# A change to a kernel

A Trainium2 kernel in raw Bass. Each change is traced through the code before it is run; then its result is given, and at the end why.

## The inputs

From the reference program:

~~~python
D_MODEL = 1024
BATCH = 1
SEQ = 256
DEPTH = 1
A_HEADS = 8
A_HEAD_DIM = 64
A_WIDTH = A_HEADS * A_HEAD_DIM
MOBA_BLOCK = 256
MOBA_TOPK = 3
MOBA_Q_CHUNK = 32
REL_BUCKETS = 32
REL_MAX_DIST = 128
B_HEADS = 8
B_HEAD_DIM = 64
B_WIDTH = B_HEADS * B_HEAD_DIM
DECAY_LORA = 64
AAA_LORA = 64
GATE_LORA = 160
GN_EPS = 64e-5
COL_A = 3 * A_WIDTH
COL_B = 3 * B_WIDTH + DECAY_LORA + AAA_LORA + GATE_LORA
COL_G = 2 * D_MODEL
TOTAL_IN = COL_A + COL_B + COL_G
PEER_HEADS = 8
PEER_NKEYS = 128
PEER_EXPERTS = PEER_NKEYS * PEER_NKEYS
PEER_TOPK = 16
PEER_QDIM = 256
PEER_HALF = PEER_QDIM // 2
PEER_CHUNK = 128
RMS_EPS = 1e-6
NEG = -1e30
kernel_name = 'moba_rwkv7_peer_hybrid'
_drawn_inputs = setup_inputs
def setup_inputs(seed: int = 0) -> dict:
    key = jax.random.key(seed)
    ks = jax.random.split(key, 26)
    f32 = jnp.float32
    L = DEPTH
    def nrm(k, shape, scale):
        return jax.random.normal(k, shape, f32) * scale
    ratio = jnp.arange(B_WIDTH, dtype=f32) / (B_WIDTH - 1)
    return {
        'x': nrm(ks[0], (BATCH, SEQ, D_MODEL), 1.0),
        'norm1_g': 1.0 + nrm(ks[1], (L, D_MODEL), 0.02),
        'w_in': nrm(ks[2], (L, D_MODEL, TOTAL_IN), D_MODEL ** -0.5),
        'rwkv_mu': jax.random.uniform(ks[3], (L, COL_B), f32),
        'w0': (-6.5 + 5.0 * ratio ** 0.85)[None, :] + nrm(ks[4], (L, B_WIDTH), 0.1),
        'w_lora_up': nrm(ks[5], (L, DECAY_LORA, B_WIDTH), 0.1),
        'a0': nrm(ks[6], (L, B_WIDTH), 0.1),
        'a_lora_up': nrm(ks[7], (L, AAA_LORA, B_WIDTH), AAA_LORA ** -0.5),
        'g_lora_up': nrm(ks[8], (L, GATE_LORA, B_WIDTH), GATE_LORA ** -0.5),
        'k_k': 0.85 + nrm(ks[9], (L, B_WIDTH), 0.05),
        'k_a': 1.0 + nrm(ks[10], (L, B_WIDTH), 0.05),
        'r_k': nrm(ks[11], (L, B_HEADS, B_HEAD_DIM), 0.1),
        'lnx_g': 1.0 + nrm(ks[12], (L, B_WIDTH), 0.02),
        'lnx_b': nrm(ks[13], (L, B_WIDTH), 0.02),
        'w_proj_a': nrm(ks[14], (L, A_WIDTH, D_MODEL), A_WIDTH ** -0.5),
        'w_proj_b': nrm(ks[15], (L, B_WIDTH, D_MODEL), B_WIDTH ** -0.5),
        'w_out': nrm(ks[16], (L, D_MODEL, D_MODEL), D_MODEL ** -0.5),
        'norm2_g': 1.0 + nrm(ks[17], (L, D_MODEL), 0.02),
        'peer_wq': nrm(ks[18], (L, D_MODEL, PEER_HEADS * PEER_QDIM), D_MODEL ** -0.5),
        'peer_subkeys': nrm(ks[19], (L, PEER_HEADS, 2, PEER_NKEYS, PEER_HALF), PEER_HALF ** -0.5),
        'peer_u': nrm(ks[20], (L, PEER_EXPERTS, D_MODEL), D_MODEL ** -0.5),
        'peer_v': nrm(ks[21], (L, PEER_EXPERTS, D_MODEL), 0.5),
        'rel_bias': nrm(ks[22], (A_HEADS, REL_BUCKETS), 0.5),
        'normf_g': 1.0 + nrm(ks[23], (D_MODEL,), 0.02),
    }
def setup_inputs(seed=0):
    import zlib
    import numpy as np
    out = dict(_drawn_inputs(seed))
    spreads = {}
    factors = {'lnx_g': 2.976, 'lnx_b': 2.873, 'normf_g': 2.902}
    for name, (base, spread) in spreads.items():
        noise = np.random.default_rng([zlib.crc32(name.encode()), seed]).standard_normal(out[name].shape)
        drawn = base * np.exp(spread * noise) if base else spread * noise
        out[name] = jnp.asarray(drawn.astype(out[name].dtype))
    for name, factor in factors.items():
        out[name] = (out[name] * factor).astype(out[name].dtype)
    return out
~~~

## The kernel

This version passes the check below. Parts that the changes do not touch are left out, as marked.

~~~python
import math
from contextlib import ExitStack
import concourse.bass as bass
from concourse import mybir
F32 = mybir.dt.float32
F32R = mybir.dt.float32r
F16 = mybir.dt.float16
U32 = mybir.dt.uint32
ALU = mybir.AluOpType
ACT = mybir.ActivationFunctionType
AX_X = mybir.AxisListType.X
P = 128
T = 256
NT = T // P
D = 1024
KT = D // P
HEADS = 8
HD = 64
W = HEADS * HD
CT = W // P
LORA = 64
GLORA = 160
NMIX = 15
NB_GATE = 16
MIX_AT = [0, 1, 2, 3, 4, 5, 6, 7, 8, 9, 11, 13, 15, 16, 17]
GATE_AT = [10, 12, 14] + list(range(30, 43))
U_QKV = 18
ACT_IN = 2 * CT + NB_GATE
U_PROJ = NMIX + ACT_IN + CT
LO_FIRST = 1
PLAIN_UNITS = 6
NKEYS = 128
TOPK = 16
LO_QUERY = 3
RMS_EPS = 1e-6
GN_EPS = 64e-5
NEG = -1e30
LOWEST = -3.0e38
RAW = 4
HALF = NKEYS // 2
PICKS_AT = 12
GATE_UNIT = 2.0 ** 14
V_N1, V_N2 = 0, 8
V_W0, V_A0, V_KK, V_KA, V_RK, V_LG, V_LB = 16, 20, 24, 28, 32, 36, 40
V_MU = 44
NVEC = V_MU + NMIX
V_KEEP = NVEC
C_ID, C_CEN, C_BLK, C_IOTA, C_M4, C_NM1, C_LV = 0, 128, 256, 384, 512, 1280, 1536
LEVELS = [2, 4, 8, 16, 32, 64]
NCONST = C_LV + 128 * len(LEVELS)
def block_program(nc, x_t, w_in, w_proj, w_out, w_q, u_t, v_t, vecs, gain_row, lora_wa, lora_g, rel_bias_t, bucket_onehot,
                  consts, subkeys_t, out):
    with ExitStack() as ctx:
        def sb(name, shape, dt=F32):
            return ctx.enter_context(nc.sbuf_tensor(name, shape, dt))
        def sem(name):
            return ctx.enter_context(nc.semaphore(name))
        arena_at = -(-nc.sbuf_base // 32) * 32
        arena = sb("arena", [P, P * T])
        xT = sb("xT", [P, KT, T])
        xh = sb("xh", [P, KT, T], F32R)
        xl = sb("xl", [P, KT, T], F32R)
# ... lines 63 to 80 left out
        small = sb("small", [P, 96])
# ... lines 82 to 84 left out
        PS = ctx.enter_context(nc.psum_tensor("PS", [P, 8, 512], F32))
        bias_dram = nc.dram_tensor("bias_rows", [HEADS, 512], F32, kind="Internal").ap()
# ... lines 87 to 94 left out
        def area(a, n, *shape):
            v = arena[:, a:a + n]
            if len(shape) == 2:
                return v.rearrange("p (a b) -> p a b", b=shape[1])
            if len(shape) == 3:
                return v.rearrange("p (a b c) -> p a b c", b=shape[1], c=shape[2])
            return v
        early_gates = nc.alloc_sbuf_tensor_at("early_gates", [P, 4, T], F32, offset=early_at)
        late_gates = area(0, 6 * T, 6, T)
        def gate(m):
            if m < 4:
                return early_gates[:, m, :]
            if m < 7:
                return con[:, (C_M4 + T, C_M4 + 2 * T, C_NM1)[m - 4]:][:, 0:T]
            return area(3072 + T * (m - 7), T) if m < 10 else late_gates[:, m - 10, :]
        oh = nc.alloc_sbuf_tensor_at("oh", [P, KT, T], F32R, offset=arena_at + 4 * 4096)
        ol = nc.alloc_sbuf_tensor_at("ol", [P, KT, T], F32R, offset=arena_at + 4 * 6144)
        R0 = 8192
        ones, x_rms, x_root_sb = i1T[:, 0:P], gT[:], i2T[:]
        warm = nc.alloc_sbuf_tensor_at("warm", [P, T], F32R, offset=early_at + 12 * T)
        uh = nc.alloc_sbuf_tensor_at("uh", [P, KT, T], F32R, offset=arena_at + 4 * (R0 + 4096))
        ul = nc.alloc_sbuf_tensor_at("ul", [P, KT, T], F32R, offset=arena_at + 4 * (R0 + 6144))
        sq = area(R0 + 10240, 2048, KT, T)
        xn = area(R0 + 15360, 2048, KT, T)
        normed = (sq, xn)
        qA, kA = area(3072, 1024, CT, T), area(4096, 1024, CT, T)
        Sb = area(0, 3072, HEADS, 384)
        vtokA = area(5120, 1024, NT, W)
        PT2 = area(7168, 1024, HEADS, P)
        PT01 = hot[:].rearrange("p a b c d -> p (a b c d)").rearrange("p (h k) -> p h k", h=HEADS)
        mixw, mixg = area(R0 + 21504, 256, 1, T), area(R0 + 21760, 512, 2, T)
        kB, vB, rB = area(R0 + 16384, 1024, CT, T), area(R0 + 17408, 1024, CT, T), area(R0 + 18432, 1024, CT, T)
        mix = [mixw[:, 0, :]] + [kB[:, c, :] for c in range(CT)] + [mixg[:, c, :] for c in range(2)]
        mix += [rB[:, c, :] for c in range(CT)] + [vB[:, c, :] for c in range(CT)]
        rowsb = area(R0 + 1024, 512)
        relb = area(R0 + 1536, 8)
        lwa = area(R0 + 22528, 512)
# ... lines 132 to 134 left out
        def slot(n):
            return area(R0 + 1024 * n, 1024, CT, T)
        gB, bonus, bh, kh, vtok = slot(0), slot(1), slot(4), slot(5), area(R0 + 6144, 1024, NT, W)
        KR = area(R0 + 2048, 2048, CT, 2, T)
# ... lines 139 to 141 left out
        Lz = area(R0 + 10240, CT * 257, CT, 257)
# ... lines 143 to 145 left out
        grow = PS[:, 4:6, :].rearrange("p b (c t) -> p (b c) t", c=2)
# ... lines 147 to 151 left out
        WT = area(R0 + 18432, 1024, 8, P)
        VT = [area(R0 + 19456, 1024, 8, P), area(R0 + 20480, 1024, 8, P)]
# ... lines 154 to 156 left out
        ST = area(R0 + 24064, 512, 2, CT, HD)
# ... lines 158 to 163 left out
        S = area(22528, 4096, 2, 16, P)
# ... lines 165 to 176 left out
        def query_reversed(a):
            return a.rearrange("p (n t) -> p n t", t=P)[:, :, ::-1]
        def crossing(a, n):
            if n == HD:
                return a[:, :, HD:P]
            return a.rearrange("p a (j b) -> p (a j) b", b=4 * n)[:, :, n:3 * n]
        def staying(a, n):
            if n == HD:
                return a[:, :, 0:HD]
            return a.rearrange("p a (j k n) -> p (a j) k n", k=4, n=n)[:, :, 0::3, :]
        def pairs(q):
            return slice(2 * q, 2 * q + 2)
        def turn(a):
            return a.rearrange("p c (n t) -> p c n t", t=P)
        def columns(a, m):
            return a[..., ::-1] if chunk_head(m)[1] else a
        def bcast4(a):
            return con[:, a:a + P].unsqueeze(1).to_broadcast([P, 4, P])
# ... lines 195 to 210 left out
        sq_made, ss_made, rms_ps, scaled = sem("sq_made"), sem("ss_made"), sem("rms_spread"), sem("scaled")
        xh_made, xl_dve, xl_pool = sem("xh_made"), sem("xl_made_by_vector"), sem("xl_made_by_gpsimd")
# ... lines 213 to 225 left out
        mid_made, e_made, kk_sq, g_lor_ps = sem("mid_made"), sem("e_made"), sem("kk_sq"), sem("lora_g_ps")
# ... lines 227 to 253 left out
        U_OUT = U_PROJ + KT
        U_Q = U_OUT + KT
        U_U = U_Q + 2 * HEADS
        U_V = U_U + NKEYS
        def unit_bank(g):
            if g in MIX_AT:
                return MIX_AT.index(g) % 3
            if g == 30:
                return 5
            return g % 2 if g >= U_QKV else 3
        def copied(g):
            return 2 + g + 1 - len([u for u in MIX_AT + list(range(26, 30)) if u <= g])
        block = ctx.enter_context(nc.Block())
        @block.sync
        def _(sp):
            def load(src, j):
                sp.dma_start(raw[:, j, :], src).then_inc(landed[j], 16)
            for q in (0, 2, 3):
                sp.dma_start(xT[:, 2 * q:2 * q + 2, :], x_t[:, 2 * q:2 * q + 2, :]).then_inc(x_in[q], 16)
            for j in range(RAW):
                load(w_in[j], j)
# ... lines 275 to 323 left out
        def _(pe):
            mm = nc.tensor.matmul
            LO_POOL_IN = U_Q - LO_FIRST + LO_QUERY
            LO_DVE_Q = LO_FIRST - LO_QUERY - U_Q
            LO_DVE_V = LO_FIRST + 2 * HEADS - LO_QUERY - (U_V + 2)
            LO_POOL_V = LO_POOL_IN + NKEYS
            def splits_ready(g, lo_sem, lo_count):
                pe.wait_ge(hi_made, g + 1)
                pe.wait_ge(lo_sem, lo_count)
            def product(ps, s, mh, ml, k0=0, k1=KT, tile_ready=None):
                for k in range(k0, k1):
                    if tile_ready:
                        tile_ready(k)
                    c = slice(P * k, P * k + P)
                    mm(ps, hi[:, s, c], mh[:, k, :], start=(k == k0), stop=False)
                    mm(ps, hi[:, s, c], ml[:, k, :], start=False, stop=False)
                    last = mm(ps, lo[:, s, c], mh[:, k, :], start=False, stop=(k == k1 - 1))
                return last
            def spread_rms(bank):
                pe.wait_ge(root_made, 1)
                for t in range(NT):
                    last = mm(PS[:, bank, P * t:P * t + P], rms[:, t:t + 1].to_broadcast([P, P]), ident, start=True,
                              stop=True)
                last.then_inc(rms_ps, 1)
            def low_part_made(n):
                def wait(k):
                    if n == 0:
                        pe.wait_ge(xl_dve, k + 1)
                    elif k < XL_POOL:
                        pe.wait_ge(xl_pool, k + 1)
                    else:
                        pe.wait_ge(xl_dve, KT + k - XL_POOL + 1)
                return wait
            pe.sem_inc(act_evac, 2)
# ... lines 358 to 385 left out
            def in_unit(g, tile_ready=None):
                splits_ready(g, lo_pool, g + 1 - LO_FIRST)
                before = [p for p in range(g) if unit_bank(p) == unit_bank(g) and p not in range(26, 30)]
                if before and before[-1] in MIX_AT:
                    pe.wait_ge(mix_made, MIX_AT.index(before[-1]) + 1)
                elif before:
                    pe.wait_ge(act_evac, copied(before[-1]))
                if g < PLAIN_UNITS:
                    product(PS[:, unit_bank(g), 0:T], g % 4, uh, ul).then_inc(unit_done, 1)
                else:
                    product(PS[:, unit_bank(g), 0:T], g % 4, xh, xl, tile_ready=tile_ready).then_inc(unit_done, 1)
            def units(*gs):
                for g in gs:
                    in_unit(g)
            pe.wait_ge(lora_in, 80)
            pe.wait_ge(dve_step, REL_ROW)
            mm(PS[0:8, 3, :], relb[0:33, 0:8], bonehot[0:33, :], start=True, stop=True).then_inc(rows_ps, 1)
            units(3, 4)
            pe.wait_ge(lor_act, 1)
            pe.wait_ge(rows_sb, 1)
            for c in range(CT):
                col, o = slice(P * c, P * c + P), slice(T * (c % 2), T * (c % 2) + T)
                b = 3 + 2 * (c // 2)
                mm(PS[:, b, o], lwa[0:LORA, col], mixw[0:LORA, 0, :], start=True, stop=True)
                last = mm(PS[:, b + 1, o], lwa[LORA:P, col], mixw[LORA:P, 0, :], start=True, stop=True)
                if c % 2:
                    last.then_inc(lor_ps, 1)
            units(5)
            in_unit(6, low_part_made(0))
            def head_sums(banks, src, done):
                for c in range(CT):
                    last = mm(PS[:, banks[c // 2], T * (c % 2):T * (c % 2) + T], blk, src[:, c, :], start=True,
                              stop=True)
                    if c % 2:
                        last.then_inc(done, 1)
# ... lines 421 to 483 left out
            def flip(q):
                for i in range(2):
                    last = nc.tensor.transpose(PS[:, q, P * i:P * i + P], WT[:, 2 * q + i, :], ident)
                last.then_inc(flip_ps, 1)
# ... lines 488 to 512 left out
            def p_turned(*heads):
                pe.wait_ge(vA_sb, 2)
                for h in heads:
                    pe.wait_ge(p_made, 2 * h + 2)
                    if h >= 2:
                        pe.wait_ge(pt_sb, 2 * (h - 1))
                    for n in range(3):
                        last = nc.tensor.transpose(PS[:, 6 + h % 2, P * n:P * n + P], Sb[:, h, P * n:P * n + P], ident)
                    last.then_inc(pt_ps, 1)
# ... lines 522 to 591 left out
            for g in range(U_OUT, U_Q):
# ... lines 593 to 598 left out
                product(PS[:, OUT_BANKS[k % 4], 0:T], g % 4, xh, xl,
                        tile_ready=(lambda k: pe.wait_ge(y_made, k + 1)) if k == 0 else None).then_inc(unit_done, 1)
            def query_unit(i, j, tile_ready=None, first=False):
                if first and j == 0:
                    splits_ready(U_Q, lo_dve, LO_FIRST + 1)
                elif first:
                    splits_ready(U_Q + j, lo_pool, U_Q - LO_FIRST + j)
                else:
                    splits_ready(4 * i + (U_Q + j), lo_dve, 4 * i + (U_Q + j + 1 + LO_DVE_Q))
                pe.wait_ge(act_evac, 4 * i + (ACT_IN + j + 1))
                product(PS[:, j % 2, 0:T], (U_Q + j) % 4, oh, ol, tile_ready=tile_ready).then_inc(unit_done, 1)
# ... lines 610 to 635 left out
            def expert_unit(i, j, tile_ready=None):
                splits_ready(4 * i + (U_U + j), lo_pool, 4 * i + (LO_POOL_IN + j + 1))
                product(PS[:, U_BANKS[j], 0:T], (U_U + j) % 4, xh, xl, tile_ready=tile_ready).then_inc(unit_done, 1)
            def gated_unit(i, j):
                n = 4 * i + (j - HALF)
                expert_unit(i, j)
                pe.wait_ge(hot_made, n + 1)
                pe.wait_ge(low_made, n + 1)
                pe.wait_ge(gates_used, n + 1)
                for k in range(4):
                    o = PS[:, 2 + j % 2, P * k:P * k + P]
                    mm(o, oh1[:, j % 2, k, :], oh2[:, j % 2, k, :], start=True, stop=False)
                    last = mm(o, oh1_low[:, j % 2, k, :], oh2[:, j % 2, k, :], start=False, stop=True)
                last.then_inc(hot_ps, 1)
# ... lines 650 to 678 left out
            def residual(n):
                for b in (2 * n, 2 * n + 1):
                    for k in range(4):
                        mm(PS[:, b, P * k:P * k + P], xT[:, 4 * (b % 2) + k, P * n:P * n + P], ident, start=(k == 0),
                           stop=False, skip_group_check=True)
            def accumulate(j, b, last=False):
                w, o = (U_V + j) % 4, PS[:, b, :]
                t = slice(P * (b // 2), P * (b // 2) + P)
                c = slice(512 * (b % 2), 512 * (b % 2) + 512)
                mm(o, gh[:, j, t], hi[:, w, c], start=False, stop=False, skip_group_check=True)
                mm(o, gl[:, j, t], hi[:, w, c], start=False, stop=False, skip_group_check=True)
                return mm(o, gh[:, j, t], lo[:, w, c], start=False, stop=last, skip_group_check=True)
            def operands_ready(i, j):
                splits_ready(4 * i + (U_V + j), lo_dve, 4 * i + (U_V + j + 1 + LO_DVE_V))
                pe.wait_ge(gh_made, 4 * i + (j + 1))
                pe.wait_ge(gl_made, 4 * i + (j + 1))
            def whole_unit(i, j):
                operands_ready(i, j)
                for b in range(4):
                    last = accumulate(j, b)
                last.then_inc(unit_done, 1)
# ... lines 700 to 728 left out
        @block.scalar
        def _(act):
            def make_hi(G, j):
                act.wait_ge(landed[j], 16 * G + 16)
                nc.scalar.copy(hi[:, j, :], raw[:, j, :]).then_inc(hi_made, 1)
            def hi_ahead(base, i, j):
                make_hi(i + (base + j + 2) // 4, (base + j + 2) % 4)
            def rms_root():
                act.wait_ge(inv_made, 1)
                nc.scalar.activation(rms[:, 0:2], rms[:, 0:2], ACT.Sqrt).then_inc(root_made, 1)
            def operand_high(n, k0=0, k1=KT):
                for k in range(k0, k1):
                    act.wait_ge(scaled, KT * n + k + 1)
                    nc.scalar.copy(xh[:, k, :], normed[n][:, k, :]).then_inc(xh_made, 1)
            nc.scalar.dma_start(vec[:, 0:NVEC], vecs).then_inc(vec_in, 16)
            nc.scalar.dma_start(xT[:, 2:4, :], x_t[:, 2:4, :]).then_inc(x_in[1], 16)
            nc.scalar.preload_act_table(ACT.Sqrt)
            act.wait_ge(vec_in, 16)
            for q in range(4):
                act.wait_ge(x_in[q], 16)
                for k in (2 * q, 2 * q + 1):
                    nc.scalar.activation(uh[:, k, :], xT[:, k, :], ACT.Copy, scale=vec[:, V_N1 + k:V_N1 + k + 1]
                                         ).then_inc(uh_made, 1)
            make_hi(0, 0)
            act.wait_ge(ss_ps, 1)
            act.wait_ge(eps_made, 2)
            nc.scalar.activation(x_root_sb, PS[:, 7, 0:T], ACT.Sqrt, scale=1.0 / D, bias=rms_eps).then_inc(x_root, 1)
            for j in range(1, RAW):
                make_hi(0, j)
            act.wait_ge(x_rms_made, 1)
            nc.scalar.copy(PS[:, 7, 0:T], x_rms).then_inc(x_inv_made, 1)
            def finished(g):
                if g >= 2:
                    if g != MIX_AT[10]:
                        hi_ahead(g, 0, 0)
                if g < PLAIN_UNITS:
                    act.wait_ge(unit_scaled, g + 1)
                else:
                    act.wait_ge(unit_done, g + 1)
                return PS[:, unit_bank(g), 0:T]
            def mix_evac(*gs):
                for i in gs:
                    nc.scalar.activation(mix[i], finished(MIX_AT[i]), ACT.Copy, scale=vec[:, V_KEEP + i:V_KEEP + i + 1]
                                         ).then_inc(mix_half, 1)
            def evac(*gs):
                for g in gs:
                    c = (g - U_QKV) % CT
                    if g < U_QKV + CT:
                        nc.scalar.copy(query_reversed(qA[:, c, :]), finished(g).rearrange("p (n t) -> p n t", t=P)
                                       ).then_inc(act_evac, 1)
                    else:
                        nc.scalar.copy(kA[:, c, :], finished(g)).then_inc(act_evac, 1)
            def gate_evac(*gs):
                for g in gs:
                    nc.scalar.activation(gate(GATE_AT.index(g)), finished(g), ACT.Sigmoid).then_inc(act_evac, 1)
            def gate_copy(*gs):
                for g in gs:
                    nc.scalar.copy(gate(GATE_AT.index(g)), finished(g)).then_inc(act_evac, 1)
            act.wait_ge(keep_made, 1)
            mix_evac(0)
# ... lines 789 to 795 left out
            act.wait_ge(rows_ps, 1)
            nc.scalar.copy(rowsb[0:HEADS, :], PS[0:HEADS, 3, :]).then_inc(rows_sb, 1)
            mix_evac(3, 4)
            for c2 in range(2):
                act.wait_ge(lor_ps, c2 + 1)
                for dst, v0, b in ((lw, V_W0, 3), (aB, V_A0, 4)):
                    for c in (2 * c2, 2 * c2 + 1):
                        nc.scalar.activation(dst[:, c, :], PS[:, b + 2 * c2, T * (c % 2):T * (c % 2) + T], ACT.Sigmoid,
                                             bias=vec[:, v0 + c:v0 + c + 1]).then_inc(lor_sb, 1)
            mix_evac(5, 6)
            act.wait_ge(mix_made, 7)
# ... lines 807 to 810 left out
                nc.scalar.activation(PS[:, KK_BANKS[b], :], PS[:, KK_BANKS[b], :], ACT.Sqrt).then_inc(kk_root, 1)
            mix_evac(7, 8)
            for b in range(2):
                act.wait_ge(g_lor_ps, b + 1)
                nc.scalar.copy(gB[:, 2 * b:2 * b + 2, :].rearrange("p a b -> p (a b)"), PS[:, 4 + b, :]).then_inc(lor_g, 1)
            mix_evac(9)
            gate_copy(10)
            decay = math.exp(-0.5)
            hi_ahead(MIX_AT[10], 0, 0)
            act.wait_ge(mid_made, 1)
            act.wait_ge(lor_g, 2)
            nc.scalar.activation(fall_0, fall_0, ACT.Exp, scale=decay).then_inc(e_made, 1)
            for c in range(CT):
                for n in range(NT):
                    m, t = 40 + 2 * c + n, slice(P * n, P * n + P)
                    nc.scalar.activation(grow[:, c, t], Lz[:, c, P * n + 1:P * n + P + 1], ACT.Exp, bias=small[:, m:m + 1],
                                         scale=decay).then_inc(e_made, 1)
            mix_evac(10)
            gate_copy(12)
            mix_evac(11)
            act.wait_ge(kk_made, 1)
            for c in range(CT):
                for n in range(NT):
                    m = 32 + 2 * c + n
                    nc.scalar.activation(fall[:, c, n, :], Lz[:, c, P * n + 1:P * n + P + 1], ACT.Exp,
                                         bias=small[:, m:m + 1], scale=-decay).then_inc(e_made, 1)
            gate_copy(14)
            mix_evac(12, 13)
            nc.scalar.activation(small[:, 48:52], small[:, 52:56], ACT.Exp, scale=decay).then_inc(e_made, 1)
            mix_evac(14)
            evac(18, 19, 20, 21)
            for n, dst in enumerate((vtok[:, 0, :], vtok[:, 1, :], tokk, tokb)):
                act.wait_ge(tok_ps, n + 1)
                nc.scalar.copy(dst, PS[:, (6, 7, 2, 3)[n], :]).then_inc(tok_sb, 1)
            evac(*range(22, 26))
            for g in range(26, 30):
                hi_ahead(g, 0, 0)
            act.wait_ge(unit_done, 30)
            for n in range(NT):
                nc.scalar.copy(vtokA[:, n, :], PS[:, 2 + n, :]).then_inc(vA_sb, 1)
            gate_copy(30)
            def exponential(h, n):
                act.wait_ge(sc_max, n + 1)
                a, b = (0, P) if n == 0 else (P, P + T)
                nc.scalar.activation(Sb[:, h, a:b], Sb[:, h, a:b], ACT.Exp, bias=small[:, 8 * n + h:8 * n + h + 1],
                                     accum_out=small[:, 16 + 8 * n + h:17 + 8 * n + h]).then_inc(sc_exp, 1)
            for n in range(4 * len(LEVELS)):
                act.wait_ge(flip_ps, n + 1)
                q = n % 4
                nc.scalar.copy(W8[:, 2 * q:2 * q + 2, :].rearrange("p a b -> p (a b)"), PS[:, q, 0:T]).then_inc(flip_sb, 1)
                if 4 <= n < 20 and q == 3:
                    for e in range(n - 7, n - 3):
                        exponential(e % HEADS, e // HEADS)
            def normalise(*heads):
                act.wait_ge(sum_inv, 1)
                for h in heads:
                    for n, a, b in ((0, 0, P), (1, P, P + T)):
                        nc.scalar.activation(Sb[:, h, a:b], Sb[:, h, a:b], ACT.Copy,
                                             scale=small[:, 16 + 8 * n + h:17 + 8 * n + h]).then_inc(p_made, 1)
            def p_columns(*heads):
                for h in heads:
                    act.wait_ge(pt_ps, h + 1)
                    nc.scalar.copy(PT01[:, h, :], PS[:, 6 + h % 2, 0:T]).then_inc(pt_sb, 1)
                    nc.scalar.copy(PT2[:, h, :], PS[:, 6 + h % 2, T:T + P]).then_inc(pt_sb, 1)
            nc.scalar.preload_act_table(ACT.Sigmoid)
            normalise(0, 1)
# ... lines 877 to 897 left out
            for b in range(2):
                act.wait_ge(var_ps, b + 1)
                nc.scalar.activation(rstd[:, 2 * b:2 * b + 2, :].rearrange("p a b -> p (a b)"), PS[:, 4 + b, :], ACT.Sqrt,
                                     scale=1.0 / HD, bias=gn_eps).then_inc(gn_root, 1)
            def output_high(b):
                act.wait_ge(on_made, b + 1)
                nc.scalar.copy(oh[:, 4 + 2 * b:6 + 2 * b, :].rearrange("p a b -> p (a b)"), PS[:, 6 + b, :]
                               ).then_inc(oh_made, 1)
# ... lines 906 to 912 left out
            for g in range(U_PROJ, U_OUT):
# ... lines 914 to 916 left out
                act.wait_ge(ysum_made, k + 1)
                nc.scalar.copy(xh[:, k, :], PS[:, PROJ_BANKS[k % 4], 0:T]).then_inc(yh_made, 1)
            for g in range(U_OUT, U_Q):
                k = g - U_OUT
                hi_ahead(g, 0, 0)
                h = PS[:, OUT_BANKS[k % 4], 0:T]
                act.wait_ge(h_made, k + 1)
                nc.scalar.activation(oh[:, k, :], h, ACT.Copy, scale=vec[:, V_N2 + k:V_N2 + k + 1]).then_inc(qh_made, 1)
                nc.scalar.copy(xT[:, k, :], h).then_inc(h_kept, 1)
            def query_evac(i, j):
                hi_ahead(U_Q, i, j)
                act.wait_ge(unit_done, 4 * i + (U_Q + j + 1))
                nc.scalar.copy(qT[:, 4 * i + j, :], PS[:, j % 2, 0:T]).then_inc(act_evac, 1)
            nc.scalar.preload_act_table(ACT.Sqrt)
            for j in range(4):
# ... lines 932 to 941 left out
            act.wait_ge(xl_pool, XL_POOL)
            act.wait_ge(xl_dve, 2 * KT - XL_POOL)
            for m in range(8):
                act.wait_ge(score_ps, m + 1)
                nc.scalar.activation(S[:, m // 4, 4 * (m % 4):4 * (m % 4) + 4, :].rearrange("p a b -> p (a b)"),
                                     PS[:, 4 + m % 4, :], ACT.Copy, scale=rms[:, m // 4:m // 4 + 1]).then_inc(score_sb, 1)
            nc.scalar.preload_act_table(ACT.Gelu)
            with act.Fori(0, PICKS_AT) as i:
# ... lines 950 to 954 left out
            act.wait_ge(shift_made, 2)
            nc.scalar.activation(bvs, bvs, ACT.Exp).then_inc(exp_made, 1)
            nc.scalar.preload_act_table(ACT.Gelu)
            for j in range(4):
# ... lines 959 to 967 left out
            def low_one_hots(i, j):
                n = 4 * i + j
                act.wait_ge(hot_made, n + 1)
                for k in range(4):
                    last = nc.scalar.activation(oh1_low[:, j % 2, k, :], oh1[:, j % 2, k, :], ACT.Copy,
                                                scale=gt[:, bass.ds(16 * i + (4 * j + k), 1)])
                last.then_inc(low_made, 1)
            def second_half_gelu(i, j):
                hi_ahead(U_U + HALF, i, j)
                act.wait_ge(unit_done, 4 * i + (U_U + HALF + j + 1))
                h = PS[:, U_BANKS[j], 0:T]
                nc.scalar.activation(h, h, ACT.Gelu).then_inc(act_evac, 1)
# ... lines 980 to 989 left out
            def make_gh(i, j):
                act.wait_ge(unit_done, 4 * i + (U_V + j - 3))
                nc.scalar.copy(gh[:, j % 4, :], coef[:, 4 * i + j, :]).then_inc(gh_made, 1)
            act.wait_ge(gates_used, HALF + 2)
            make_gh(0, 0)
# ... lines 995 to 1004 left out
            def squares(b):
                act.wait_ge(acc_done, b + 1)
                nc.scalar.activation(sq.rearrange("p a b -> p (a b)")[:, 512 * b:512 * b + 512], PS[:, b, :], ACT.Square,
                                     accum_out=rms[:, b:b + 1]).then_inc(fin_sq, 1)
            def root(n):
                act.wait_ge(fin_inv, n + 1)
                nc.scalar.activation(rms[:, 3 * n:3 * n + 1], rms[:, 3 * n:3 * n + 1], ACT.Sqrt).then_inc(fin_root, 1)
# ... lines 1012 to 1018 left out
            act.wait_ge(gained, 1)
            nc.scalar.activation(result[:, 1, 0:512], PS[:, 2, :], ACT.Copy, scale=rms[:, 3:4]).then_inc(fin_act, 1)
            act.wait_ge(fin_act, 1)
            nc.scalar.dma_start(out_tiles[1, :, 0:512], result[:, 1, 0:512]).then_inc(stored, 16)
        @block.gpsimd
        def _(pool):
            def make_lo(base, i, j):
                pool.wait_ge(hi_made, 4 * i + (base + j + 1))
                w = (base + j) % 4
                nc.gpsimd.tensor_tensor(lo[:, w, :], raw[:, w, :], hi[:, w, :].bitcast(F32),
                                        ALU.subtract).then_inc(lo_pool, 1)
            def operand_low():
                for k in range(XL_POOL):
                    pool.wait_ge(xh_made, KT + k + 1)
                    nc.gpsimd.tensor_tensor(xl[:, k, :], xn[:, k, :], xh[:, k, :].bitcast(F32),
                                            ALU.subtract).then_inc(xl_pool, 1)
# ... lines 1035 to 1056 left out
        def _(dve):
            steps = [0]
            def link(ins):
                steps[0] += 1
                ins.then_inc(dve_step, 1)
                dve.wait_ge(dve_step, steps[0])
            V = nc.vector
            def make_lo(base, i, j):
                w = (base + j) % 4
                dve.wait_ge(hi_made, 4 * i + (base + j + 1))
                V.tensor_tensor(lo[:, w, :], raw[:, w, :], hi[:, w, :].bitcast(F32),
                                ALU.subtract).then_inc(lo_dve, 1)
            def per_channel(a):
                return vec[:, a:a + 1]
            def rms_inverse(dst, src, inv):
                link(V.tensor_scalar(dst, src, 1.0 / D, RMS_EPS, ALU.mult, ALU.add))
                V.reciprocal(dst, dst).then_inc(inv, 1)
            def rms_scale(n, gain, bank, k0=0, k1=KT):
                if n:
                    dve.wait_ge(rms_ps, 1)
                for k in range(k0, k1):
                    V.scalar_tensor_tensor(out=normed[n][:, k, :], in0=xT[:, k, :], scalar=per_channel(gain + k),
                                           in1=PS[:, bank, 0:T], op0=ALU.mult, op1=ALU.mult).then_inc(scaled, 1)
            def operand_low(n, k0, k1):
                for k in range(k0, k1):
                    dve.wait_ge(xh_made, KT * n + k + 1)
                    V.tensor_tensor(xl[:, k, :], normed[n][:, k, :], xh[:, k, :].bitcast(F32),
                                    ALU.subtract).then_inc(xl_dve, 1)
            V.memset(warm[:].bitcast(F32), 1.0).then_inc(ones_made, 1)
            V.memset(ones, 1.0).then_inc(ones_made, 1)
            V.memset(lg1, 0.0).then_inc(dve_step, 1)
            V.memset(relb[0:64, :], NEG).then_inc(dve_step, 1)
            steps[0] += 2
            V.memset(gn_eps, GN_EPS).then_inc(eps_made, 1)
            V.memset(rms_eps, RMS_EPS).then_inc(eps_made, 1)
            def square_x(q):
                dve.wait_ge(x_in[q], 16)
                x2 = xT[:, 2 * q:2 * q + 2, :]
                V.tensor_tensor(sq[:, 2 * q:2 * q + 2, :], x2, x2, ALU.mult).then_inc(sq_dve, 1)
            def split_low(*ks):
                for k in ks:
                    dve.wait_ge(uh_made, k + 1)
                    V.scalar_tensor_tensor(out=ul[:, k, :], in0=xT[:, k, :], scalar=per_channel(V_N1 + k),
                                           in1=uh[:, k, :].bitcast(F32), op0=ALU.mult, op1=ALU.subtract).then_inc(ul_made, 1)
            square_x(0)
# ... lines 1102 to 1110 left out
            V.tensor_scalar(vec[:, V_KEEP:V_KEEP + NMIX], vec[:, V_MU:V_MU + NMIX], -1.0, 1.0, ALU.mult,
                            ALU.add).then_inc(keep_made, 1)
            def rescale(g):
                dve.wait_ge(unit_done, g + 1)
                V.tensor_tensor(PS[:, unit_bank(g), 0:T], PS[:, unit_bank(g), 0:T], x_rms, ALU.mult).then_inc(unit_scaled, 1)
            def mix_in(*gs):
                for g in gs:
                    if MIX_AT[g] < PLAIN_UNITS:
                        dve.wait_ge(unit_scaled, g + 1)
                    dve.wait_ge(mix_half, g + 1)
                    V.scalar_tensor_tensor(out=mix[g][:, 1:T], in0=PS[:, unit_bank(MIX_AT[g]), 0:T - 1], scalar=per_channel(V_MU + g),
                                           in1=mix[g][:, 1:T], op0=ALU.mult, op1=ALU.add).then_inc(mix_made, 1)
            dve.wait_ge(x_rms_made, 1)
            rescale(0)
            dve.wait_ge(x_inv_made, 1)
            rms_scale(0, V_N1, 7, 0, 2)
            mix_in(0)
            rms_scale(0, V_N1, 7, 2, 4)
            rescale(1)
            operand_low(0, 0, 2)
            rms_scale(0, V_N1, 7, 4, 8)
            mix_in(1)
            operand_low(0, 2, 4)
            rescale(2)
            operand_low(0, 4, 6)
            mix_in(2)
            operand_low(0, 6, 8)
            rescale(3)
            dve.wait_ge(xl_dve, KT)
            V.memset(scan_ones, 1.0)
            V.memset(Lz[:, :, 0:1], 0.0)
            mix_in(3)
            rescale(4)
            mix_in(4)
            rescale(5)
            dve.wait_ge(mix_made, 5)
            for c in range(CT):
                last = V.tensor_scalar(kk[:, c, :], kB[:, c, :], per_channel(V_KK + c), None, ALU.mult)
            link(last)
            V.tensor_tensor(tmp, kk, kk, ALU.mult).then_inc(kk_sq, 1)
            dve.wait_ge(const_in, 16)
            for c in range(CT):
                last = V.tensor_scalar(blk_rk[:, c, :], blk, per_channel(V_RK + c), None, ALU.mult)
            last.then_inc(blk_made, 1)
            mix_in(5, 6)
            def scan(*cs):
                for c in cs:
                    dve.wait_ge(lor_sb, 4 * (c // 2) + c % 2 + 1)
                    last = V.tensor_tensor_scan(Lz[:, c, 1:T + 1], scan_ones, lw[:, c, :], 0.0, ALU.mult, ALU.add)
                return last
# ... lines 1161 to 1186 left out
            V.tensor_tensor(rk, rB, k2, ALU.mult).then_inc(rkv_made, 1)
            dve.wait_ge(e_made, 1 + 2 * CT)
            V.tensor_tensor(kh, k2, grow, ALU.mult)
            mix_in(11)
# ... lines 1191 to 1193 left out
            mix_in(12)
            dve.wait_ge(e_made, 1 + 4 * CT)
            V.tensor_tensor(turn(KR[:, :, 0, :])[..., 1:P], fall[..., 0:P - 1], turn(kk)[..., 1:P], ALU.mult)
            V.tensor_tensor(KR[:, :, 0, 0:T:P], kk[:, :, 0:T:P], fall_0, ALU.mult)
# ... lines 1198 to 1218 left out
            def triangle(h):
                return mats[:, :, 2, :].rearrange("p (n h c) t -> p h n c t", n=2, h=2)[:, h]
            def chunks(a):
                return a.rearrange("p (n c) t -> p n c t", n=2)
            def bcast8(a):
                return con[:, a:a + P].unsqueeze(1).to_broadcast([P, 8, P])
# ... lines 1225 to 1237 left out
            dve.wait_ge(sc_sb, HEADS)
            V.tensor_reduce(small[:, 0:8], Sb[:, :, 0:P], AX_X, ALU.max, negate=True).then_inc(sc_max, 1)
            V.tensor_reduce(small[:, 8:16], Sb[:, :, P:P + T], AX_X, ALU.max, negate=True).then_inc(sc_max, 1)
            for lv, size in enumerate(LEVELS):
                across = con[:, C_LV + P * lv:C_LV + P * lv + P].unsqueeze(1).to_broadcast([P, 2, P])
# ... lines 1243 to 1255 left out
            dve.wait_ge(sc_exp, 16)
            V.reciprocal(small[:, 16:32], small[:, 16:32]).then_inc(sum_inv, 1)
            for n in range(NT):
                dve.wait_ge(g_ps, n + 1)
# ... lines 1260 to 1277 left out
            def half_bank(b):
                return PS[:, 6 + b, :].rearrange("p (a b) -> p a b", a=2)
# ... lines 1280 to 1302 left out
            def y_low(k):
                dve.wait_ge(yh_made, k + 1)
                V.tensor_tensor(xl[:, k, :], PS[:, PROJ_BANKS[k % 4], 0:T], xh[:, k, :].bitcast(F32),
                                ALU.subtract).then_inc(y_made, 1)
# ... lines 1307 to 1318 left out
            def query_low(k):
                dve.wait_ge(qh_made, k + 1)
                dve.wait_ge(h_kept, k + 1)
                V.scalar_tensor_tensor(out=ol[:, k, :], in0=PS[:, OUT_BANKS[k % 4], 0:T], scalar=per_channel(V_N2 + k),
                                       in1=oh[:, k, :].bitcast(F32), op0=ALU.mult, op1=ALU.subtract).then_inc(ql_made, 1)
            def square(k):
                h = PS[:, OUT_BANKS[k % 4], 0:T]
                dve.wait_ge(h_kept, k + 1)
                V.tensor_tensor(sq[:, k, :], h, xT[:, k, :], ALU.mult).then_inc(sq_made, 1)
            for k in range(KT):
                h = PS[:, OUT_BANKS[k % 4], 0:T]
                dve.wait_ge(unit_done, U_OUT + k + 1)
                V.tensor_tensor(h, xT[:, k, :], h, ALU.add).then_inc(h_made, 1)
                if k:
                    square(k - 1)
# ... lines 1334 to 1338 left out
            dve.wait_ge(sq_made, KT)
            V.tensor_reduce(gt[:], sq.rearrange("p k t -> p t k"), AX_X, ALU.add).then_inc(sums_made, 1)
            dve.wait_ge(ss_made, 1)
            rms_inverse(rms[:, 0:2], PS[:, 7, 0:2], inv_made)
# ... lines 1343 to 1353 left out
            for n in range(NT):
                def top16(values, vals, idx):
                    N = len(values)
# ... lines 1357 to 1397 left out
                b3 = bvs[:, n, :].rearrange("p (h k) -> p h k", k=TOPK)
                V.tensor_copy(small[:, 0:8].unsqueeze(2), b3[:, :, 0:1]).then_inc(dve_step, 1)
                steps[0] += 1
                dve.wait_ge(dve_step, steps[0])
# ... lines 1402 to 1423 left out
            def one_hots(i, j):
                dve.wait_ge(hot_ps, 4 * i + (j + 1))
                for k in range(4):
                    t = 16 * i + (4 * j + k)
                    V.tensor_scalar(oh1[:, j % 2, k, :], iota_ps, i1T[:, bass.ds(t, 1)], gT[:, bass.ds(t, 1)],
                                    ALU.is_equal, ALU.mult)
                V.tensor_tensor(oh2[:, j % 2], iota_ps.unsqueeze(1).to_broadcast([P, 4, P]),
                                i2T[:, bass.ds(16 * i + 4 * j, 4)].unsqueeze(2).to_broadcast([P, 4, P]),
                                ALU.is_equal).then_inc(hot_made, 1)
            def coefficients(i, j):
                n = 4 * i + j
                dve.wait_ge(hot_ps, n + 3)
                dve.wait_ge(coef_made, n + 2)
                c = coef[:, :, bass.ds(4 * n, 4)]
                V.scalar_tensor_tensor(out=c, in0=PS[:, 2 + j % 2, :].rearrange("p (t k) -> p k t", t=4),
                                       scalar=1.0 / GATE_UNIT, in1=c, op0=ALU.mult, op1=ALU.mult).then_inc(gates_used, 1)
                dve.wait_ge(act_evac, n + (2 + ACT_IN + 16 + HALF + 1))
                dve.wait_ge(gates_used, n + 3)
                c = coef[:, n + HALF, :]
                V.tensor_tensor(c, PS[:, U_BANKS[j], 0:T], c, ALU.mult).then_inc(coef_made, 1)
# ... lines 1444 to 1455 left out
            def make_gl(i, j):
                dve.wait_ge(gh_made, 4 * i + (j + 1))
                V.tensor_tensor(gl[:, j, :], coef[:, 4 * i + j, :], gh[:, j, :].bitcast(F32),
                                ALU.subtract).then_inc(gl_made, 1)
# ... lines 1460 to 1483 left out
            link(V.tensor_scalar(rms[:, 3:4], rms[:, 3:4], rms[:, 2:3], 1.0 / D, ALU.add, ALU.mult))
            V.reciprocal(rms[:, 3:4], rms[:, 3:4]).then_inc(fin_inv, 1)
            dve.wait_ge(fin_root, 2)
            V.scalar_tensor_tensor(out=result[:, 1, 512:D], in0=PS[:, 3, :], scalar=rms[:, 3:4], in1=gain_all[:, 512:D],
                                   op0=ALU.mult, op1=ALU.mult).then_inc(fin_sb, 1)
XL_POOL = 5
KK_BANKS = [6, 7]
S_BANKS = [6, 7, 4]
U_BANKS = [0, 1, 4, 5]
PROJ_BANKS = [6, 7, 0, 1]
OUT_BANKS = [2, 3, 4, 5]
REL_ROW = 2
BIAS_OUT, BIAS_IN = 5, 8
MAT_ORDER = [8 * n + 4 * h + c for n in range(2) for c in range(4) for h in range(2)]
def chunk_head(m):
    return m // 8, HD * (m % 8 // 4), m % 4
def shape_constants(np):
    r = np.arange(P)
    c = np.zeros((P, NCONST), np.float32)
    c[:, C_ID:C_ID + P] = np.eye(P)
    c[:, C_CEN:C_CEN + P] = np.eye(P) - (r[:, None] // HD == r[None, :] // HD) / HD
    c[:, C_BLK:C_BLK + P] = r[:, None] // HD == r[None, :] // HD
    c[:, C_IOTA:C_IOTA + P] = r[None, :]
    strict, incl = r[None, :] > r[:, None], r[None, :] >= r[:, None]
    for n, m in enumerate((strict, incl, strict[:, ::-1], incl[:, ::-1], strict.T, incl.T)):
        c[:, C_M4 + P * n:C_M4 + P * n + P] = m
    def lower_left(n):
        t, s = r[:, None], r[None, :]
        return (t // (2 * n) == s // (2 * n)) & (t // n % 2 == 1) & (s // n % 2 == 0)
# ... lines 1513 to 1529 left out
def kernel(**inputs):
# ... lines 1531 to 1535 left out
    def units(w):
        n = w.shape[1] // P
        return _np.ascontiguousarray(w.reshape(KT, P, n, P).transpose(2, 1, 0, 3)).reshape(n, P, D)
    def cols(a):
        return a.reshape(-1, P).T
# ... lines 1541 to 1577 left out
    for name, a in arrays.items():
        a = _np.ascontiguousarray(a)
        sent[f"in_{name}"] = a
        args.append(nc.dram_tensor(f"in_{name}", a.shape, _mybir.dt.from_np(a.dtype), kind="ExternalInput").ap())
    args.append(nc.dram_tensor("out_0", (T, D), F32, kind="ExternalOutput").ap())
# ... lines 1583 to 1586 left out
~~~

## The check

Each version is built for the chip and then run in the instruction-level simulator with its race detector on. The run must end, and the outputs must be finite and agree with the reference within bounds. A version can fail by a data race, a semaphore race, a deadlock, NaN or inf, wrong values, a read of memory that it has not written, or a refusal by the build. The simulator fills memory that was never written with NaN and refuses most reads of bytes that still belong to an earlier tile.

## Change 1, to the kernel above

~~~diff
--- before.py
+++ after.py
@@ -116,7 +116,8 @@
         ul = nc.alloc_sbuf_tensor_at("ul", [P, KT, T], F32R, offset=arena_at + 4 * (R0 + 6144))
         sq = area(R0 + 10240, 2048, KT, T)
         xn = area(R0 + 15360, 2048, KT, T)
-        normed = (sq, xn)
+        def normed(n, k):
+            return xn[:, k, :] if n else PS[:, 4 + k // 2 % 3, T * (k % 2):T * (k % 2) + T]
         qA, kA = area(3072, 1024, CT, T), area(4096, 1024, CT, T)
         Sb = area(0, 3072, HEADS, 384)
         vtokA = area(5120, 1024, NT, W)
@@ -403,6 +404,7 @@
             units(3, 4)
             pe.wait_ge(lor_act, 1)
             pe.wait_ge(rows_sb, 1)
+            pe.wait_ge(xl_dve, KT)
             for c in range(CT):
                 col, o = slice(P * c, P * c + P), slice(T * (c % 2), T * (c % 2) + T)
                 b = 3 + 2 * (c // 2)
@@ -738,8 +740,8 @@
                 nc.scalar.activation(rms[:, 0:2], rms[:, 0:2], ACT.Sqrt).then_inc(root_made, 1)
             def operand_high(n, k0=0, k1=KT):
                 for k in range(k0, k1):
-                    act.wait_ge(scaled, KT * n + k + 1)
-                    nc.scalar.copy(xh[:, k, :], normed[n][:, k, :]).then_inc(xh_made, 1)
+                    act.wait_ge(scaled, KT * n + (k if n else k | 1) + 1)
+                    nc.scalar.copy(xh[:, k, :], normed(n, k)).then_inc(xh_made, 1)
             nc.scalar.dma_start(vec[:, 0:NVEC], vecs).then_inc(vec_in, 16)
             nc.scalar.dma_start(xT[:, 2:4, :], x_t[:, 2:4, :]).then_inc(x_in[1], 16)
             nc.scalar.preload_act_table(ACT.Sqrt)
@@ -759,7 +761,7 @@
             nc.scalar.copy(PS[:, 7, 0:T], x_rms).then_inc(x_inv_made, 1)
             def finished(g):
                 if g >= 2:
-                    if g != MIX_AT[10]:
+                    if g not in (MIX_AT[10], 12):
                         hi_ahead(g, 0, 0)
                 if g < PLAIN_UNITS:
                     act.wait_ge(unit_scaled, g + 1)
@@ -820,12 +822,16 @@
             act.wait_ge(mid_made, 1)
             act.wait_ge(lor_g, 2)
             nc.scalar.activation(fall_0, fall_0, ACT.Exp, scale=decay).then_inc(e_made, 1)
-            for c in range(CT):
-                for n in range(NT):
-                    m, t = 40 + 2 * c + n, slice(P * n, P * n + P)
-                    nc.scalar.activation(grow[:, c, t], Lz[:, c, P * n + 1:P * n + P + 1], ACT.Exp, bias=small[:, m:m + 1],
-                                         scale=decay).then_inc(e_made, 1)
+            def growing(*cs):
+                for c in cs:
+                    for n in range(NT):
+                        m, t = 40 + 2 * c + n, slice(P * n, P * n + P)
+                        nc.scalar.activation(grow[:, c, t], Lz[:, c, P * n + 1:P * n + P + 1], ACT.Exp,
+                                             bias=small[:, m:m + 1], scale=decay).then_inc(e_made, 1)
+            growing(0, 1)
             mix_evac(10)
+            hi_ahead(12, 0, 0)
+            growing(2, 3)
             gate_copy(12)
             mix_evac(11)
             act.wait_ge(kk_made, 1)
@@ -1075,12 +1081,12 @@
                 if n:
                     dve.wait_ge(rms_ps, 1)
                 for k in range(k0, k1):
-                    V.scalar_tensor_tensor(out=normed[n][:, k, :], in0=xT[:, k, :], scalar=per_channel(gain + k),
+                    V.scalar_tensor_tensor(out=normed(n, k), in0=xT[:, k, :], scalar=per_channel(gain + k),
                                            in1=PS[:, bank, 0:T], op0=ALU.mult, op1=ALU.mult).then_inc(scaled, 1)
             def operand_low(n, k0, k1):
                 for k in range(k0, k1):
-                    dve.wait_ge(xh_made, KT * n + k + 1)
-                    V.tensor_tensor(xl[:, k, :], normed[n][:, k, :], xh[:, k, :].bitcast(F32),
+                    dve.wait_ge(xh_made, KT * n + (k if n else k | 1) + 1)
+                    V.tensor_tensor(xl[:, k, :], normed(n, k), xh[:, k, :].bitcast(F32),
                                     ALU.subtract).then_inc(xl_dve, 1)
             V.memset(warm[:].bitcast(F32), 1.0).then_inc(ones_made, 1)
             V.memset(ones, 1.0).then_inc(ones_made, 1)
@@ -1128,15 +1134,16 @@
             rms_scale(0, V_N1, 7, 2, 4)
             rescale(1)
             operand_low(0, 0, 2)
-            rms_scale(0, V_N1, 7, 4, 8)
             mix_in(1)
+            rescale(2)
+            rms_scale(0, V_N1, 7, 4, 6)
             operand_low(0, 2, 4)
-            rescale(2)
+            mix_in(2)
+            dve.wait_ge(xl_dve, 2)
+            rms_scale(0, V_N1, 7, 6, 8)
             operand_low(0, 4, 6)
-            mix_in(2)
+            rescale(3)
             operand_low(0, 6, 8)
-            rescale(3)
-            dve.wait_ge(xl_dve, KT)
             V.memset(scan_ones, 1.0)
             V.memset(Lz[:, :, 0:1], 0.0)
             mix_in(3)
@@ -1493,7 +1500,7 @@
 PROJ_BANKS = [6, 7, 0, 1]
 OUT_BANKS = [2, 3, 4, 5]
 REL_ROW = 2
-BIAS_OUT, BIAS_IN = 5, 8
+BIAS_OUT, BIAS_IN = 9, 12
 MAT_ORDER = [8 * n + 4 * h + c for n in range(2) for c in range(4) for h in range(2)]
 def chunk_head(m):
     return m // 8, HD * (m % 8 // 4), m % 4
~~~

### Trace

1. The diff, hunk by hunk.
 - `normed` becomes a function: `n=1` gives `xn`, `n=0` gives PSUM bank `4 + k//2 % 3`.
 - PE gains `pe.wait_ge(xl_dve, KT)` before the lora matmuls on banks 3 to 6.
 - ACT `operand_high` waits `scaled` at `k | 1` for n=0.
 - `finished` also skips the hi step for g=12.
 - `growing` is split in two around `mix_evac(10)` and an explicit `hi_ahead(12, 0, 0)`.
 - DVE `rms_scale` and `operand_low` use the function, with the `k | 1` wait on `xh_made`.
 - The DVE start is reordered, `wait_ge(xl_dve, 2)` is added and `wait_ge(xl_dve, KT)` is removed.
 - `BIAS_OUT, BIAS_IN` go from 5, 8 to 9, 12.

2. Banks of `normed(0, k)`. Since `//` and `%` bind left to right, k=0,1 give bank 4, k=2,3 bank 5, k=4,5 bank 6 and k=6,7 bank 4 again. Each is 256 fp32 at column 0 or 256, so a pair fills one 2 KiB bank.
 `rms_scale` has SBUF `xT` as in0 and bank 7 as its single PSUM tensor input. `operand_low` has PSUM in0 and SBUF `xh`. The Trainium skill's page on PSUM allows one PSUM tensor input on VectorE and 4-byte writes there. ACT may read it. Legal; no GpSimd touch, since pool's `operand_low` names `xn` directly.

3. Can ACT read one half of a bank while DVE writes the other? The skill's PSUM page makes any two-engine meeting in one bank and quadrant a collision. For k=2, ACT waits `scaled >= 4`, so both halves of bank 5 have completed; k=6 waits 8. On the return, `operand_low` for k=2 waits `xh_made >= 4`, so both ACT reads are complete before DVE reads. Closed in both directions. The waits also order DVE's reread of its own PSUM writes, through ACT.

4. Reuse of bank 4 by k=6. `rms_scale(0, V_N1, 7, 6, 8)` overwrites k=0,1. Their ACT reads ended before `operand_low(0, 0, 2)`, which waits `xh_made >= 2`. DVE's own two reads are covered by `dve.wait_ge(xl_dve, 2)`. `xl_dve` is raised in issue order by DVE alone here, so 2 means k=0,1. Closed.

5. Other users of banks 4 to 6 in that span. `unit_bank` gives 0, 1, 2 for mixing units, 3 for the others below 18. Bias rows use 3, x sums use 7. The lora matmuls use `b = 3 + 2 * (c // 2)` and `b + 1`: 3, 4, then 5, 6. They now follow `xl_dve >= 8`, which means all DVE reads are done and, through `xh_made`, all ACT reads. `KK_BANKS` and g lora come later on PE. The warm-up matmuls' banks (lines 358 to 385) are not printed.

6. Does the new PE wait close a cycle? It follows `units(3, 4)`. Unit 3 needs bank 0 free, `mix_made >= 1`; unit 4 needs `mix_made >= 2`. DVE reaches `operand_low(0, 6, 8)` after `rescale(3)`, needing `unit_done >= 4`, which PE issued before the wait. DVE needs no lora result before then. No cycle here.

7. The DVE order against ACT. DVE now runs `rescale(0)`, scale 0-3, `mix_in(0)` in between, `rescale(1)`, low 0-1, `mix_in(1)`, `rescale(2)`, scale 4-5, low 2-3, `mix_in(2)`, scale 6-7, low 4-5, `rescale(3)`, low 6-7.
 `mix_in(1)` needs `mix_half >= 2` with `scaled` at 4; `mix_in(2)` needs `mix_half >= 3` with `scaled` at 6. Does ACT issue `operand_high` for k of 4 or more before `mix_evac(1)`, or for 6 or more before `mix_evac(2)`? Either would deadlock.
 The ACT interleaving is in lines 789 to 795, not printed and not altered. The old DVE order placed low 4-5 before `mix_in(2)` and low 6-7 after, and new `mix_in(2)` precedes scale 6-7 only; nothing printed contradicts it. This stays open, without a printed failure.

8. `rescale(2)` moved earlier waits `unit_done >= 3`. Unit 2 uses bank 2 for the first time, and needs `hi_made >= 3` and `lo_pool >= 2`, made from ACT's `make_hi(0, j)` loop before `x_rms_made`. `mix_in(3)` still finds `unit_scaled >= 4` from `rescale(3)`. `unit_scaled` rises in order 1 to 4. Closed.

9. The removed `xl_dve >= KT` before the memsets. Old normed values lay in `sq`, at R0+10240, which `Lz` overlays. Now `sq` holds only x squares. Their reader is PE for the sum: it increments `ss_ps`, ACT makes `x_root`, then DVE makes `x_rms_made`, which it awaits before `rescale(0)`. So `V.memset(Lz[:, :, 0:1], 0.0)` follows the last read. `scan_ones` is placed on a line not printed; the removed wait covered the DVE low subtracts, which now read PSUM and `xh` and write `xl`. `xh` and `xl` are separate tensors. Closed as far as printed.

10. Bank 7. ACT writes it, then `x_inv_made`; DVE reads it for scale 0 to 7. The later kk sums reach banks 6 and 7 only after PE's `xl_dve >= 8`, which follows scale 7 through `scaled`, `xh_made`, `xl_dve`. Closed.

11. n=1. ACT waits `KT + k + 1`, DVE the same, and `normed(1, k)` is `xn[:, k, :]`. Unchanged. All printed `normed` uses are calls.

12. The hi step for 12. Old order: unit 13 (explicit), then `mix_evac(10)` (g=11, skipped), then `finished(12)` made unit 14. New order: unit 13, `mix_evac(10)`, explicit `hi_ahead(12, 0, 0)` giving (12+2)//4=3, slot 2, unit 14; `finished(12)` skips. `hi_made` gains the same increments in the same order. Slot 2 held unit 10, complete by `gate_copy(10)`'s `unit_done >= 11`. Closed.

13. `growing`. c=0,1 write bank 4, c=2,3 bank 5; total `e_made` is 1+4+4 = 9, meeting `1 + 2 * CT`. `mix_evac(10)` now precedes four of them and waits `unit_done >= 12`. Could unit 11 need `e_made` of 6 to 9? Its printed waits are splits and bank 1 through `mix_made >= 8`; PE code between is not printed. DVE's `mix_in(10)` must precede the `e_made` 9 wait, as only `mix_in(11)` follows it in print; receiving `mix_half` 11 earlier helps it. `lor_g >= 2` already cleared the ACT reads of banks 4 and 5, and `kh` reads `grow` only at 9. Closed on printed lines.

14. `BIAS_OUT`, `BIAS_IN`. Their uses are on SP lines not printed. The bias rows come from `rows_sb`, signalled before ACT's `mix_evac(3, 4)`, so position 9 finds it ready; the DRAM write still precedes the read by position. No printed counter uses the constants.

15. Weighing. No fault is found in print. The riskiest new access is the second write of bank 4 by k=6,7, closed by `dve.wait_ge(xl_dve, 2)` behind `xh_made >= 2`; the lora overwrite of banks 4 to 6 is closed by `pe.wait_ge(xl_dve, KT)`. The remaining doubt is a deadlock through the unseen ACT interleaving of step 7, and next a collision with unseen PE work. The forecast is a pass.

Verdict before the run: it passes the check (chance of passing: 79 in 100).

### Result

The version passed the check.

## Why change 1 passed

A near version failed with a data race:

~~~text
PsumBankConflict: PSUM bank conflict (core 0): Activation READ(PS) and the earlier DVE WRITE(PS) both use PSUM bank 4, partitions 0-31, and nothing orders them: the earlier instruction is DVE instruction #24 and engine Activation is only synchronized with DVE instructions through #23.
[cut]
~~~

From that version to this one:

~~~diff
--- before.py
+++ after.py
@@ -741,5 +741,5 @@
             def operand_high(n, k0=0, k1=KT):
                 for k in range(k0, k1):
-                    act.wait_ge(scaled, KT * n + k + 1)
+                    act.wait_ge(scaled, KT * n + (k if n else k | 1) + 1)
                     nc.scalar.copy(xh[:, k, :], normed(n, k)).then_inc(xh_made, 1)
             nc.scalar.dma_start(vec[:, 0:NVEC], vecs).then_inc(vec_in, 16)
@@ -1086,5 +1086,5 @@
             def operand_low(n, k0, k1):
                 for k in range(k0, k1):
-                    dve.wait_ge(xh_made, KT * n + k + 1)
+                    dve.wait_ge(xh_made, KT * n + (k if n else k | 1) + 1)
                     V.tensor_tensor(xl[:, k, :], normed(n, k), xh[:, k, :].bitcast(F32),
                                     ALU.subtract).then_inc(xl_dve, 1)
~~~

The riskiest edit moves `normed(0, k)` from `sq` into PSUM, where k = 0 and 1 share bank 4, then 2 and 3 bank 5, 4 and 5 bank 6, and 6 and 7 bank 4 again. DVE writes the halves separately while ACT consumes them. The rule, from the PSUM skill page and the message, is that two engines' accesses to one bank and quadrant need an order even at disjoint columns.

In `operand_high`, `(k if n else k | 1) + 1` makes ACT wait for both writes of a pair: `scaled` 2, 4, 6, 8. The near version waited for k + 1, so for k = 0 one write sufficed. Its message says ACT was synchronized through DVE #23 while #24 wrote bank 4; the pair is likely the k = 0 read and the k = 1 write.

The same expression in `operand_low` stops DVE reading one half while ACT still reads the other. No run shows that line alone missing: not run.

Reuse of bank 4 by k = 6 and 7 follows ACT's reads through `xh_made` 2 and DVE's own through `dve.wait_ge(xl_dve, 2)`. `pe.wait_ge(xl_dve, KT)` holds the lora matmuls off banks 4 to 6. The simulator pass proves nothing about the chip.

The trace in hindsight. The forecast was right. Step 3 decided it, with steps 4 and 5 covering reuse of the banks.

Step 7 says "new `mix_in(2)` precedes scale 6-7 only"; it also precedes `operand_low(0, 4, 6)`, `rescale(3)` and `operand_low(0, 6, 8)`. Step 13 says "only `mix_in(11)` follows it in print"; `mix_in(12)` is printed after it too.

Step 7's ACT interleaving, step 5's warm-up banks, step 9's place for `scan_ones`, step 13's PE code and step 14's bias positions rested on left-out lines. The pass settles the deadlock doubt of step 7 and, for this simulator run, the doubts about those unseen accesses.

To carry over. When an intermediate shared by two engines moves into PSUM with several pieces per bank, check that each engine's access is ordered, before or after, with the other engine's accesses to every piece in the same bank and quadrant, on the write side and on the read side, and not only to its own piece.
